# A change to a kernel

A Trainium2 kernel in raw Bass. Each change is traced through the code before it is run; then its result is given, and at the end why.

## The inputs

From the reference program:

~~~python
D_MODEL = 1024
BATCH = 1
SEQ = 512
DEPTH = 1
HEAD_DIM = 64
SB_HEADS = 8
SB_WIDTH = SB_HEADS * HEAD_DIM
RW_HEADS = 8
RW_WIDTH = RW_HEADS * HEAD_DIM
DECAY_LORA = 64
ICLR_LORA = 64
GATE_LORA = 160
N_BRANCHES = 2
SHIFT_WIDTH = 3 * RW_WIDTH + DECAY_LORA + ICLR_LORA + GATE_LORA
IN_COLS = 3 * SB_WIDTH + SHIFT_WIDTH + N_BRANCHES * D_MODEL
N_GROUPS = 4
EXPERTS_PER_GROUP = 8
N_EXPERTS = N_GROUPS * EXPERTS_PER_GROUP
TOP_K_IN_GROUP = 2
D_EXPERT = 512
Q_BLOCK = 128
NORM_EPS = 1e-6
GN_EPS = 64e-5
L2_EPS = 1e-12
kernel_name = 'hybrid_stickbreak_rwkv7_hmoe_block'
_drawn_inputs = setup_inputs
def setup_inputs(seed: int = 0) -> dict:
    key = jax.random.key(seed)
    ks = jax.random.split(key, 32)
    f32 = jnp.float32
    L = DEPTH
    def nrm(k, shape, scale):
        return jax.random.normal(k, shape, f32) * scale
    return {
        'x': nrm(ks[0], (BATCH, SEQ, D_MODEL), 1.0),
        'c': nrm(ks[1], (BATCH, D_MODEL), 1.0),
        'w_mod': nrm(ks[2], (L, D_MODEL, 6 * D_MODEL), 0.5 * D_MODEL ** -0.5),
        'b_mod': nrm(ks[3], (L, 6 * D_MODEL), 0.01),
        'norm_gains': 1.0 + nrm(ks[4], (L, 4, D_MODEL), 0.02),
        'w_in': nrm(ks[5], (L, D_MODEL, IN_COLS), D_MODEL ** -0.5),
        'gate_bias': nrm(ks[6], (L, N_BRANCHES * D_MODEL), 0.01),
        'shift_mu': jax.random.uniform(ks[7], (L, SHIFT_WIDTH), f32),
        'w0': nrm(ks[8], (L, RW_WIDTH), 0.5),
        'w_decay_up': nrm(ks[9], (L, DECAY_LORA, RW_WIDTH), 0.5 * DECAY_LORA ** -0.5),
        'a0': nrm(ks[10], (L, RW_WIDTH), 0.1),
        'w_iclr_up': nrm(ks[11], (L, ICLR_LORA, RW_WIDTH), ICLR_LORA ** -0.5),
        'w_gate_up': nrm(ks[12], (L, GATE_LORA, RW_WIDTH), GATE_LORA ** -0.5),
        'k_k': 0.85 + nrm(ks[13], (L, RW_WIDTH), 0.05),
        'k_a': 1.0 + nrm(ks[14], (L, RW_WIDTH), 0.05),
        'r_k': nrm(ks[15], (L, RW_HEADS, HEAD_DIM), 0.1),
        'lnx_w': 1.0 + nrm(ks[16], (L, RW_WIDTH), 0.02),
        'lnx_b': nrm(ks[17], (L, RW_WIDTH), 0.01),
        'w_o_sb': nrm(ks[18], (L, SB_WIDTH, D_MODEL), SB_WIDTH ** -0.5),
        'w_o_rw': nrm(ks[19], (L, RW_WIDTH, D_MODEL), RW_WIDTH ** -0.5),
        'w_out': nrm(ks[20], (L, D_MODEL, D_MODEL), D_MODEL ** -0.5),
        'w_group': nrm(ks[21], (L, D_MODEL, N_GROUPS), D_MODEL ** -0.5),
        'w_router': nrm(ks[22], (L, D_MODEL, N_EXPERTS), D_MODEL ** -0.5),
        'w_up1': nrm(ks[23], (L, N_EXPERTS, D_MODEL, D_EXPERT), D_MODEL ** -0.5),
        'w_up3': nrm(ks[24], (L, N_EXPERTS, D_MODEL, D_EXPERT), D_MODEL ** -0.5),
        'w_down': nrm(ks[25], (L, N_EXPERTS, D_EXPERT, D_MODEL), D_EXPERT ** -0.5),
    }
def setup_inputs(seed=0):
    import zlib
    import numpy as np
    out = dict(_drawn_inputs(seed))
    spreads = {}
    factors = {'gate_bias': 7.372, 'k_k': 4.407, 'lnx_w': 3.122, 'lnx_b': 8.0}
    for name, (base, spread) in spreads.items():
        noise = np.random.default_rng([zlib.crc32(name.encode()), seed]).standard_normal(out[name].shape)
        drawn = base * np.exp(spread * noise) if base else spread * noise
        out[name] = __import__('jax').numpy.asarray(drawn.astype(out[name].dtype))
    for name, factor in factors.items():
        out[name] = (out[name] * factor).astype(out[name].dtype)
    return out
~~~

## The kernel

This version passes the check below. Parts that the changes do not touch are left out, as marked.

~~~python
from contextlib import ExitStack
import numpy as np
import concourse.bass as bass
from concourse import mybir
F32 = mybir.dt.float32
F32R = mybir.dt.float32r
I32 = mybir.dt.int32
ALU = mybir.AluOpType
ACT = mybir.ActivationFunctionType
AX = mybir.AxisListType.X
P = 128
T = 512
D = 1024
KD = D // P
NT = T // P
# ... lines 16 to 21 left out
E = 32
EG = 8
NG = 4
CAP = 64
NSET = 3
LOOPED = 30
MAXO = 18
LAST = LOOPED + MAXO
MAXB = LAST + E - LOOPED
# ... lines 31 to 91 left out
def build(nc, x, c, w_mod, b_mod, gains, w_in, gate_bias, shift_mu, w0, w_decay_up, a0, w_iclr_up, w_gate_up,
# ... lines 93 to 95 left out
    with ctx:
        def sb(name, shape, dt=F32):
            return ctx.enter_context(nc.sbuf_tensor(name, shape, dt))
        def sem(name):
            return ctx.enter_context(nc.semaphore(name))
# ... lines 101 to 105 left out
        with (nc.sbuf_tensor("results", [P, D], F32R) as yo, nc.sbuf_tensor("key_rows", [P, 2, T], F32) as key_rows,
              nc.sbuf_tensor("key_diagonals", [P, 2, NT, P], F32) as key_diag):
            pass
        h_lo_first = sb("h_lower_first", [P, 6, T], F32R)
        with (nc.sbuf_tensor("w_upper", [P, 3, KD, P], F32R) as w_hi, nc.sbuf_tensor("h_lower_last", [P, 2, T], F32R) as h_lo_last,
              nc.sbuf_tensor("w_lower1", [P, 4096], F32R) as w_lo1, nc.sbuf_tensor("w_lower2", [P, 4096], F32R) as w_lo2,
              nc.sbuf_tensor("between0", [P, 6 * 2048], F32), nc.sbuf_tensor("wo1_lower", [P, KD, T], F32R) as wo1_lower,
              nc.sbuf_tensor("between1", [P, 7 * 2048], F32), nc.sbuf_tensor("h_upper", [P, KD, T], F32R) as h_hi):
            pass
        with nc.sbuf_tensor("m_lower", [P, KD, T], F32R) as m_lower:
            pass
        with (nc.sbuf_tensor("over0", [P, 4096], F32), nc.sbuf_tensor("wo0_lower", [P, KD, 512], F32R) as wo0_lower,
              nc.sbuf_tensor("over1", [P, 4096 + 1024], F32), nc.sbuf_tensor("m_upper0", [P, 6, 512], F32R) as m_upper0,
              nc.sbuf_tensor("over2", [P, 7 * 2048], F32), nc.sbuf_tensor("wo0_upper0", [P, 4, 512], F32R) as wo0_upper0,
              nc.sbuf_tensor("over3", [P, 2048], F32), nc.sbuf_tensor("wo0_upper1", [P, 4, 512], F32R) as wo0_upper1,
              nc.sbuf_tensor("over4", [P, 2048], F32), nc.sbuf_tensor("m_upper1", [P, 2, 512], F32R) as m_upper1,
              nc.sbuf_tensor("over5", [P, 3072], F32), nc.sbuf_tensor("wo1_upper", [P, KD, 512], F32R) as wo1_upper):
            pass
        with (nc.sbuf_tensor("on0", [P, 3 * 4096 + 2 * 2048], F32), nc.sbuf_tensor("orw_upper0", [P, 2, D], F32R) as orw_upper0,
              nc.sbuf_tensor("on1", [P, 5 * 2048], F32), nc.sbuf_tensor("orw_upper1", [P, 2, D], F32R) as orw_upper1,
              nc.sbuf_tensor("on2", [P, 2048], F32), nc.sbuf_tensor("y_lower", [P, FT, T], F32R) as y_lo,
              nc.sbuf_tensor("on3", [P, 3 * 2048], F32), nc.sbuf_tensor("orw_lower1", [P, 2, D], F32R) as orw_lower1):
            pass
        ring = sb("ring", [P, 3, 4096])
        with nc.sbuf_tensor("below", [P, 10 * 2048], F32), nc.sbuf_tensor("sp_parts", [P, 4, ZW], F32R) as sp_parts:
            pass
        with nc.sbuf_tensor("under_back", [P, 12 * 2048 + 512], F32), nc.sbuf_tensor("back", [P, NSET, T], F32R) as back:
# ... lines 133 to 145 left out
        idx_i = sb("idx_i", [CAP, MAXB], I32)
        idx_now = sb("idx_now", [CAP, NSET], I32)
        nblk_i = sb("nblk_i", [1, 24], I32)
        ps = ctx.enter_context(nc.psum_tensor("ps", [P, 8, 512], F32))
# ... lines 150 to 153 left out
        def V(name, i=None, n=1):
            a, w = PAR[name]
            return par[:, a:a + w] if i is None else par[:, a + i:a + i + n]
# ... lines 157 to 208 left out
        eset_down = [(ring[:, 2, 0:2048], ring[:, 2, 2048:4096]), (S(6, 1), S(7, 1)), (S(2, 1), S(5, 1))]
        hrow = [S(14, 1)[0:CAP, 0:D], S(14, 1)[0:CAP, D:2 * D], S(13, 1)[0:CAP, D:2 * D]]
        hgT = S(12, 1)[:, 0:512].rearrange("p (k s) -> p k s", k=KD)
        sil, hid, hidT = (S(13, 1)[:, 256 * i:256 * i + 256] for i in range(3))
        acc = x1
        x1_rows = [S(i)[:, 0:D] for i in (0, 1, 15, 16)]
        route2 = ST[:, :, :].rearrange("p b n -> p (b n)")
# ... lines 216 to 221 stand in the diff
            q, o = k // 4, 512 * (k % 4)
            first, step = ((8, 2), (0, 15))[u - 1]
            return arena[:, first + q:first + q + step + 1:step, o:o + 512]
        row_out = raw[:, :, :].rearrange("p a n -> p (a n)")[:, 0:D]
        rsc = S(12, 1)
        selb = S(13, 1)[:, 0:2 * NT * MAXB].rearrange("p (c t b) -> p c t b", c=2, t=NT)
        ovb = S(13, 1)[:, 400:400 + MAXO * E].rearrange("p (m e) -> p m e", e=E)
        def rview(a, n, t):
            return rsc[:, a:a + n].rearrange("p (t n) -> p t n", t=t)
        fin_sq = S(2)[:, 0:D]
# ... lines 232 to 270 left out
        y_done, rstd1, x1_ready, rstd2, x1T_done, x1T_evac = (sem(n) for n in (
            "y_done", "rstd1", "x1_ready", "rstd2", "x1T_done", "x1T_evac"))
        half_squared = sem("half_squared")
        h2_moved, table_ready = sem("h2_moved"), sem("table_ready")
        logit_done, gsum_ready, oh_ready, rank_done, factor_ready, table_done, route_ready = (sem(n) for n in (
            "logit_done", "gsum_ready", "oh_ready", "rank_done", "factor_ready", "table_done", "route_ready"))
        w_in_sem = [[sem(f"expert_w{m}_in{u}") for m in range(3)] for u in range(NSET)]
# ... lines 278 to 285 stand in the diff
        UP_BANK, DOWN_BANK = 2, 3
        BACK_BANK, FIN_BANK = (4, 6, 4, 6), (4, 6, 0, 2)
        fin_ss, fin_sum, fin_row, fin_rstd, first_ready, fin_ready = (sem(n) for n in (
            "fin_ss", "fin_sum", "fin_row", "fin_rstd", "first_ready", "fin_ready"))
        out_stored = sem("out_stored")
        N_SMALL = 1
# ... lines 292 to 318 left out
        before = {}
        for n, sl in enumerate(slot_of):
            shared = {1: (1, 3, 4), 3: (1, 3), 4: (1, 4)}.get(sl, (sl,))
            before[n] = max([i for i in range(n) if slot_of[i] in shared], default=None)
# ... lines 323 to 388 left out
        def _(sp):
# ... lines 390 to 427 left out
            first = lambda i, m: esrc[i][:, bass.ds(2, 1), 2048 * m:2048 * m + 2048].rearrange("p a n -> p (a n)")
            first_down = dn[:, bass.ds(2, 1), :, :].rearrange("p a k n -> p (a k) n")
            sp.wait_ge(x1_ready, 2 * NT)
            for m in range(2):
                sp.dma_start(eset_up[2][0][:, 2048 * m:2048 * m + 2048], first(0, m)).then_inc(w_in_sem[2][m], 16)
            sp.dma_start(eset_down[2][0], first_down[:, 0, :]).then_inc(w_in_sem[2][2], 16)
            sp.wait_ge(logit_done, NT)
            sp.wait_ge(h2_moved, 16 * NT)
            sp.wait_ge(hrow_in[0], 16)
            for m in range(2):
                sp.dma_start(eset_up[2][1][:, 2048 * m:2048 * m + 2048], first(1, m)).then_inc(w_in_sem[2][m], 16)
            sp.dma_start(eset_down[2][1], first_down[:, 1, :]).then_inc(w_in_sem[2][2], 16)
            with sp.Fori(0, LOOPED // NSET - 1) as it:
                for u in range(NSET):
                    sp.wait_ge(up_half, NSET * it + (u + 1))
                    load_expert(sp, u, 0, NSET * it + (NSET + u))
                    sp.wait_ge(up_done, NSET * it + (u + 1))
                    load_expert(sp, u, 1, NSET * it + (NSET + u))
                    sp.wait_ge(down_done, NSET * it + (u + 1))
                    load_expert(sp, u, 2, NSET * it + (NSET + u))
            sp.wait_ge(route_ready, 1)
            n_over = sp.value_load(nblk_i[0:1, 1:2], min_val=0, max_val=MAXO // NSET)
            with sp.If(n_over > 0):
                with sp.Fori(0, n_over) as it:
                    for u in range(NSET):
                        e = sp.value_load(nblk_i[0:1, bass.ds(NSET * it + 2 + u, 1)], min_val=0, max_val=E - 1)
                        sp.wait_ge(up_half, NSET * it + (LOOPED + u + 1 - NSET))
                        load_expert(sp, u, 0, e)
                        sp.wait_ge(up_done, NSET * it + (LOOPED + u + 1 - NSET))
                        load_expert(sp, u, 1, e)
                        sp.wait_ge(down_done, NSET * it + (LOOPED + u + 1 - NSET))
# ... lines 459 to 462 left out
            again = sp.value_load(nblk_i[0:1, 20:21], min_val=LOOPED // NSET - 1, max_val=(LOOPED + MAXO) // NSET - 1)
            for u in range(E - LOOPED):
                sp.wait_ge(up_half, NSET * again + (u + 1))
                sp.sem_inc(register_pass, 1)
                load_expert(sp, u, 0, LOOPED + u)
                sp.wait_ge(up_done, NSET * again + (u + 1))
                sp.sem_inc(register_pass, 1)
                load_expert(sp, u, 1, LOOPED + u)
                sp.wait_ge(down_done, NSET * again + (u + 1))
                sp.sem_inc(register_pass, 1)
                load_expert(sp, u, 2, LOOPED + u)
            sp.wait_ge(up_done, NSET * again + NSET)
            sp.sem_inc(register_pass, 1)
            for t in range(NT):
                sp.dma_start(x1_rows[t], h2_dram[P * t:P * t + P, :]).then_inc(h2_moved, 16)
            for t in range(NT):
                sp.wait_ge(*((first_ready, t + 1) if t < NT - 1 else (fin_ready, 1)))
                sp.dma_start(out[0, P * t:P * t + P, :], acc[:, t, :]).then_inc(out_stored, 16)
            sp.wait_ge(out_stored, 16 * NT)
        @block.gpsimd
        def _(pool):
# ... lines 484 to 525 left out
            pool.wait_ge(h2_moved, 16 * NT)
            pool.wait_ge(table_ready, 1)
# ... lines 528 to 533 left out
            pool.wait_ge(route_ready, 1)
            again = pool.value_load(nblk_i[0:1, 20:21], min_val=LOOPED // NSET - 1, max_val=(LOOPED + MAXO) // NSET - 1)
# ... lines 536 to 538 left out
            pool.wait_ge(table_ready, 2)
            nc.gpsimd.tensor_copy(w_now, w_slot[:, 0:NSET]).then_inc(w_now_ready, NSET)
            with pool.Fori(0, again) as it:
                for u in range(NSET):
                    pool.wait_ge(hg_done, NSET * it + (u + 1))
                    nc.gpsimd.tensor_copy(idx_now[:, u:u + 1], idx_i[:, bass.ds(NSET * it + (NSET + u), 1)]).then_inc(idx_link, 1)
                    pool.wait_ge(idx_link, NSET * it + (u + 1))
                    pool.sem_inc(register_pass, 1)
                    gather_rows(u, idx_now[:, u:u + 1])
                    pool.wait_ge(yo_ready, NSET * it + (u + 1))
                    nc.gpsimd.tensor_copy(w_now[:, u:u + 1], w_slot[:, bass.ds(NSET * it + (NSET + u), 1)]).then_inc(w_now_ready, 1)
            for u in range(E - LOOPED):
                pool.wait_ge(hg_done, NSET * again + (u + 1))
                pool.sem_inc(register_pass, 1)
# ... lines 553 to 560 stand in the diff
            def link(ins):
                links[0] += 1
                ins.then_inc(act_link, 1)
                act.wait_ge(act_link, links[0])
            A = nc.scalar.activation
            act.dma_start(V("c"), c.rearrange("o (p k) -> p (o k)", k=KD)).then_inc(params_in, 16)
            act.dma_start(cst[:, 0:NEARLY], consts[:, 0:NEARLY]).then_inc(consts_in, 16)
# ... lines 568 to 588 left out
            for t in range(NT):
                link(A(xn[:, t, :], xin[:, t, :], ACT.Square, accum_out=V("ss", t)))
            link(A(V("ss", 0, 4), V("ss", 0, 4), ACT.Ln, scale=1.0 / D, bias=eps_rms))
            A(V("rs", 8, 4), V("ss", 0, 4), ACT.Exp, scale=-0.5).then_inc(rstd0, 1)
            act.wait_ge(mod_done, 1)
            def weight_upper(n):
# ... lines 595 to 598 left out
                A(upper(n), chunk(name, KD)[:, ks, cols], ACT.Copy).then_inc(w_rounded, 1)
            weight_upper(0)
            weight_upper(1)
            for k in range(KD):
# ... lines 603 to 605 left out
                if k % 2 == 0:
                    act.wait_ge(xT_done, k + 1)
                    A(h_first[:, k, :], ps[:, X_BANK[k], :], ACT.Identity, scale=V("A1", k), bias=V("SH1", k)).then_inc(xT_even, 1)
# ... lines 609 to 611 left out
                A(h_hi[:, k, :], h_first[:, k, :], ACT.Copy).then_inc(h_rounded, 1)
# ... lines 613 to 621 left out
            for n in range(N_RW):
                if n >= 2:
                    act.wait_ge(shifted, n - 1)
                evac(raw[0:32 if n == 2 else P, n % 2, 1:T + 1], ACT.Copy)
# ... lines 626 to 635 left out
            for f in range(FT):
                evac(S4(s_g)[:, f, :], ACT.Copy)
            act.wait_ge(cum_ready, 1)
            A(S(s_P), S(s_cum), ACT.Exp, scale=-DECAY)
            A(S(s_Pi), S(s_cum), ACT.Exp, scale=DECAY)
            A(S(s_sig), S(s_sig), ACT.Exp, scale=-DECAY).then_inc(exps_ready, 1)
# ... lines 642 to 644 left out
            A(S(s_kk2), S(s_kk2), ACT.Exp, scale=-0.5).then_inc(rn_ready, 1)
            for f in range(FT):
                weight_upper(N_RW + 4 + f)
                evac(S4(s_q)[:, f, :], ACT.Copy, scale=HD ** -0.5)
            for f in range(FT):
                weight_upper(N_RW + 8 + f)
                evac(S4(s_ka)[:, f, :], ACT.Copy)
# ... lines 652 to 654 left out
            for n in range(0, 3 * NCH, 2):
# ... lines 656 to 659 left out
                A(dst[64:128, cc, :, :], src[:, :, 64:128], ACT.Copy).then_inc(tr_act, 1)
            act.wait_ge(lora_in, 16 * 5)
            A(tri_r[:, 0, :], K("ntri"), ACT.Copy)
            A(tri_r[:, 1, :], K("nones"), ACT.Copy).then_inc(lora_tri, 1)
# ... lines 664 to 672 left out
            def round_term(h):
                act.wait_ge(sp_masked, h + 1)
                A(sp_hi[h % 2], e_buf[h % 2], ACT.Copy).then_inc(sp_rounded, 1)
# ... lines 676 to 681 left out
            def values_out(p):
                act.wait_ge(av_all, 2 * p + 2)
                A(S4(s_q)[:, p, :], ps[:, 6, :], ACT.Copy).then_inc(ysb_ready, 1)
# ... lines 685 to 700 left out
            def w_out_of_psum(n):
# ... lines 702 to 706 left out
                A(by_parity(chk[s_W][:, n % FT]), ps[:, 0:2, 0:256].rearrange("p h (c t) -> p h c t", t=C),
                  ACT.Copy).then_inc(invw_evac, 1)
            def swap_halves(f):
# ... lines 710 to 712 left out
                A(turned(s_XT, 0), turned(s_W, HD), ACT.Copy).then_inc(invt_swap, 1)
            def output_evac(n):
# ... lines 715 to 717 left out
                A(osb[:, n % 2, :], ps[:, 2 + n % 2, :], ACT.Copy).then_inc(osb_evac, 1)
# ... lines 719 to 730 left out
            for b in range(4):
                act.wait_ge(hp_done, 2 * (b // 2) + 2)
                for f0 in range(2):
                    first = 4 * (b // 2) + (b + f0) % 2
                    A(tok[s_H][:, first:first + 3:2, f0::2, :],
                      ps[:, HP_BANK[b], :].rearrange("p (c f d) -> p c f d", c=2, f=FT)[:, :, f0::2, :],
                      ACT.Copy).then_inc(hp_evac, 1)
            act.wait_ge(modc_turned, 1)
            A(shift_row, ps[:, 3, P:P + NG + E], ACT.Copy)
            link(A(prow[0:32, :], ps[0:32, 3, 0:P], ACT.Copy))
# ... lines 741 to 744 left out
            for cc in range(NCH):
# ... lines 746 to 748 left out
                A(SAs[:, cc % 2, :].rearrange("p (g b v) -> p g b v", b=2, v=HD),
                  ps[:, 4:6, 256:384].rearrange("p b (g v) -> p g b v", v=HD), ACT.Copy).then_inc(sa_evac, 1)
                act.wait_ge(yc_done, cc + 1)
                for a in (0, HD):
                    A(S4(s_y)[a:a + HD, :, C * cc:C * cc + C],
                      ps[HD - a:2 * HD - a, 7 if cc % 2 else 0, 0:256].rearrange("p (f t) -> p f t", f=FT),
                      ACT.Copy).then_inc(yc_evac, 1)
# ... lines 756 to 760 left out
            for f in range(FT):
                act.wait_ge(yrw_mean, f + 1)
                A(S4(s_y2)[:, f, :], S4(s_y)[:, f, :], ACT.Square).then_inc(gn_sq, 1)
            for f in range(FT):
                act.wait_ge(gn_sqsum, f + 1)
                link(A(S4(s_y2)[:, f, :], ps[:, GN_BANK[4 + f], :], ACT.Ln, scale=1.0 / HD, bias=eps_gn))
                A(S4(s_y2)[:, f, :], S4(s_y2)[:, f, :], ACT.Exp, scale=-0.5).then_inc(gn_rstd, 1)
            for f in range(FT):
                act.wait_ge(yrw_ready, f + 1)
                A(y_hi[f], S4(s_y)[:, f, :], ACT.Copy).then_inc(h_rounded, 1)
# ... lines 771 to 773 left out
            def output_weight_upper(half, k):
                A(wo_hi[half][k], chunk(("WO1", "WO0")[half], KD)[:, k, :], ACT.Copy).then_inc(w_rounded, 1)
            arrived(act, "WO1")
            for k in range(KD):
                output_weight_upper(0, k)
                act.wait_ge(merged_ready, k + 1)
                A(m_hi[k], merged[:, k, :], ACT.Copy).then_inc(h_rounded, 1)
# ... lines 781 to 785 left out
            for t in range(NT):
                act.wait_ge(y_done, t + 1)
                link(A(squares[:, 0:512], ps[:, t, :], ACT.Square, accum_out=V("ss", t)))
                A(V("ss", t), V("ss", t), ACT.Identity, scale=1.0 / D, bias=eps_rms).then_inc(half_squared, 1)
            for t in range(NT):
                act.wait_ge(y_done, NT + t + 1)
                A(squares[:, 0:512], ps[:, 4 + t, :], ACT.Square, accum_out=V("ss", 4 + t)).then_inc(half_squared, 1)
                act.wait_ge(half_squared, NT + t + 1)
                link(A(V("ss", 4 + t), V("ss", 4 + t), ACT.Ln, scale=1.0 / D, bias=V("ss", t)))
                A(V("rs", 4 + t), V("ss", 4 + t), ACT.Exp, scale=-0.5).then_inc(rstd1, 1)
                act.wait_ge(x1_ready, 2 * t + 2)
                if t == NT - 1:
                    act.wait_ge(x1T_done, NT + 1)
                    A(hT[:, 0:4, P * t:P * t + P], ps[:, 2, :].rearrange("p (k t) -> p k t", k=4), ACT.Copy).then_inc(x1T_evac, 1)
                link(A(squares, x1[:, t, :], ACT.Square, accum_out=V("ss", 8 + t)))
                link(A(V("ss", 8 + t), V("ss", 8 + t), ACT.Ln, scale=1.0 / D, bias=eps_rms))
                A(V("rs", 8 + t), V("ss", 8 + t), ACT.Exp, scale=-0.5).then_inc(rstd2, 1)
                if t < NT - 1:
                    act.wait_ge(x1T_done, t + 1)
                    A(hT[:, :, P * t:P * t + P], psf[:, 1024 * (t % 2):1024 * (t % 2) + D].rearrange("p (k t) -> p k t", k=KD),
                      ACT.Copy).then_inc(x1T_evac, 1)
                act.wait_ge(rstd2, t + 1)
                if t >= 2:
                    act.wait_ge(h2_moved, 16 * t)
                link(A(h2tok[:, t % 2, :], x1[:, t, :], ACT.Copy, scale=V("rs", 8 + t)))
                act.dma_start(h2_dram[P * t:P * t + P, :], h2tok[:, t % 2, :]).then_inc(h2_moved, 16)
            act.wait_ge(oh_ready, 2)
            A(rt[:, 16:32], rt[:, 0:16], ACT.Exp)
            A(rt[:, 36:40], rt[:, 32:36], ACT.Exp).then_inc(gsum_ready, 1)
            act.wait_ge(route_ready, 1)
            nc.scalar.preload_act_table_set("silu_and_others")
            again = act.value_load(nblk_i[0:1, 20:21], min_val=LOOPED // NSET - 1, max_val=(LOOPED + MAXO) // NSET - 1)
            def expert_act(blocks, weight):
                act.wait_ge(up_done, blocks)
                A(sil, ps[:, UP_BANK, 0:256], ACT.Silu).then_inc(sil_ready, 1)
                act.wait_ge(down_done, blocks)
                for a, h in ((0, 0), (HD, 512)):
                    last = A(yo[a:a + HD, h:h + 512], ps[a:a + HD, DOWN_BANK, :], ACT.Copy, scale=weight[a:a + HD, :])
                last.then_inc(yo_upper, 1)
            for u in range(NSET):
                if u == 0:
                    act.wait_ge(w_now_ready, NSET)
                expert_act(u + 1, w_now[:, u:u + 1])
            with act.Fori(0, again) as it:
                for u in range(NSET):
# ... lines 831 to 848 stand in the diff
        def _(dve):
            links = [0]
            def link(ins):
                links[0] += 1
                ins.then_inc(dve_link, 1)
                dve.wait_ge(dve_link, links[0])
            TT, TS, STT, CP = (nc.vector.tensor_tensor, nc.vector.tensor_scalar, nc.vector.scalar_tensor_tensor,
                               nc.vector.tensor_copy)
# ... lines 857 to 863 left out
            def mod_rows_out(j):
                dve.wait_ge(mod_done, j + 1)
                row, half = EARLY[j] // 2, EARLY[j] % 2
                CP(acc_e[:, row, 512 * half:512 * half + 512], ps[:, 5 + j % 2, :]).then_inc(acc_ready, 1)
            def late_steps(j, ks):
                acc, src = acc_l[j], chunk(f"MOD{4 + j}", KD)
                if ks[0] == 0:
                    arrived(dve, f"MOD{4 + j}")
                for k in ks:
                    if k == 0:
                        ins = TS(acc, src[:, k, :], V("silc", 0), None, ALU.mult)
                    else:
                        ins = STT(acc, src[:, k, :], V("silc", k), acc, ALU.mult, ALU.add)
# ... lines 877 to 887 left out
            for t in range(NT):
                TS(xn[:, t, :], xin[:, t, :], V("rs", 8 + t), None, ALU.mult).then_inc(xn_ready, 1)
            mod_rows_out(0)
            dve.wait_ge(rows_turned, 1)
            CP(par[:, 0:NROW], ps[:, 7, P:P + NROW])
            CP(par[:, PAR["bmod"][0]:PAR["bmod"][0] + 3 * KD], ps[:, 7, 2 * P:2 * P + 3 * KD]).then_inc(par_ready, 1)
            mod_rows_out(1)
            dve.wait_ge(par_ready, 1)
            def modulation_columns(half):
# ... lines 897 to 900 left out
                STT(V("A1", at, 4), V("A1", at, 4), 1.0, V("g0", at, 4), ALU.add, ALU.mult).then_inc(modcol_ready, 1)
# ... lines 902 to 923 left out
            for n, (m, dst, r_) in enumerate(order):
# ... lines 925 to 929 left out
                STT(dst, dst, V("mu", m)[0:r_, :], b[:, 1:T + 1], ALU.mult, ALU.add).then_inc(shifted, 1)
# ... lines 931 to 984 left out
            for n in range(1, 3 * NCH, 2):
# ... lines 986 to 989 left out
                CP(dst[64:128, cc, :, :], src[:, :, 64:128]).then_inc(tr_dve, 1)
            dve.wait_ge(tr_done, 3 * NCH)
            for p in range(NH // 2):
                if p >= 1:
                    dve.wait_ge(av_all, 2 * p)
                for i in range(2):
                    dve.wait_ge(log_ready, 2 * p + i + 1)
                    STT(e_buf[i], z_of[i], 0.0, l_buf[i], ALU.max, ALU.add).then_inc(sp_ready, 1)
# ... lines 998 to 1004 left out
            for j in range(NH):
                dve.wait_ge(lcol_done, j + 1)
                TT(own[:, j % 4], ps[:, LATE_BANK[j], :].rearrange("p (q n) -> p q n", q=4),
                   K("ident").rearrange("p (o n) -> p o n", o=1).broadcast_to((P, 4, P)), ALU.mult).then_inc(lcol_evac, 1)
# ... lines 1009 to 1057 left out
            for cc in range(NCH):
                if cc == 0:
                    dve.wait_ge(hp_evac, 8)
                    CP(Zs[:, :], tok[s_H][:, 0, :, :].rearrange("p f v -> p (f v)")).then_inc(zc_evac, 1)
# ... lines 1062 to 1066 left out
                if cc < NCH - 1:
                    if cc == 0:
                        dve.wait_ge(st_done, 1)
                        CP(ST[:, 1, :], ps[:, 6, 0:256]).then_inc(st_evac, 1)
# ... lines 1071 to 1077 left out
            for f in range(FT):
                dve.wait_ge(gn_sum, f + 1)
                STT(S4(s_y)[:, f, :], ps[:, GN_BANK[f], :], -1.0 / HD, S4(s_y)[:, f, :], ALU.mult, ALU.add).then_inc(yrw_mean, 1)
            for f in range(FT):
# ... lines 1082 to 1085 left out
                STT(y, y, V("lnb", f), S4(s_g)[:, f, :], ALU.add, ALU.mult).then_inc(yrw_ready, 1)
# ... lines 1087 to 1109 left out
            ident3 = K("ident").rearrange("p (o q) -> p o q", o=1)
            io = K("iota64").rearrange("p (o n) -> p o n", o=1)
            o1 = lambda a: a.rearrange("p (t o) -> p t o", o=1)
            R = rview
            ohg, tmg = R(144, 16, 4), R(160, 16, 4)
            gmax, i_g, m1, m2, i1, i2 = (o1(rt[:, a:a + 4]) for a in (40, 44, 48, 52, 56, 60))
            ml, tme, oh1, oh2, oh = (R(a, 128, 4) for a in (176, 304, 432, 560, 688))
            def logits_out(t):
                dve.wait_ge(logit_done, t + 1)
                return STT(logits[:, t, :], ps[:, 4 + t, 0:NG + E], V("rs", 8 + t), shift_row, ALU.mult, ALU.add)
            def choose(t0):
                t1 = t0 + 2
                of = lambda a: a[:, t0:t1]
                def first_max(vals, n, mx, oh_, tmp, idx):
                    link(TT(of(tmp), of(vals), bc(of(mx), n), ALU.is_lt))
                    link(STT(of(tmp), of(tmp), 64.0, io[:, :, 0:n].broadcast_to((P, 2, n)), ALU.mult, ALU.add))
                    link(nc.vector.tensor_reduce(of(idx), of(tmp), AX, ALU.min))
                    link(TT(of(oh_), io[:, :, 0:n].broadcast_to((P, 2, n)), bc(of(idx), n), ALU.is_equal))
# ... lines 1128 to 1130 left out
                og = of(ohg).rearrange("p t (g o) -> p t g o", o=1).broadcast_to((P, 2, NG, EG))
# ... lines 1132 to 1137 left out
                link(STT(of(ml), of(oh1), -2 * BIG, of(ml), ALU.mult, ALU.add))
                link(nc.vector.tensor_reduce(of(m2), of(ml), AX, ALU.max))
                first_max(ml, E, m2, oh2, tme, i2)
                link(TT(of(o1(rt[:, 32:36])), of(m2), of(m1), ALU.subtract))
                TT(of(oh), of(oh1), of(oh2), ALU.add).then_inc(oh_ready, 1)
            for t in range(NT):
# ... lines 1144 to 1152 left out
                STT(x1[:, t, 512:1024], y_late[:, t, :], V("rs", 4 + t), x1[:, t, 512:1024], ALU.mult, ALU.add).then_inc(x1_ready, 1)
                STT(x1[:, t, 0:512], y, V("rs", 4 + t), x1[:, t, 0:512], ALU.mult, ALU.add).then_inc(x1_ready, 1)
            dve.wait_ge(x1T_done, NT)
            CP(hT[:, 4:KD, P * (NT - 1):P * NT], ps[:, 3, :].rearrange("p (k t) -> p k t", k=4)).then_inc(x1T_evac, 1)
# ... lines 1157 to 1163 left out
            STT(turn.rearrange("p (c t) -> p c t", c=2), i_g.rearrange("p t o -> p o t").broadcast_to((P, 2, NT)), -float(EG),
                i12.rearrange("p (c t) -> p c t", c=2), ALU.mult, ALU.add)
            link(TS(place, i12, float(LOOPED), float(MAXO), ALU.is_ge, ALU.mult))
# ... lines 1167 to 1171 left out
            link(TT(cmp7, cnt.rearrange("p (o e) -> p o e", o=1).broadcast_to((P, 7, E)),
                    K("m64")[:, 1:8].rearrange("p (m o) -> p m o", o=1).broadcast_to((P, 7, E)), ALU.is_gt))
            link(nc.vector.tensor_reduce(nov.rearrange("p (e o) -> p e o", o=1), cmp7.rearrange("p m e -> p e m"), AX, ALU.add))
            link(nc.vector.tensor_tensor_scan(ends, K("ones")[:, 0:E], nov, float(LOOPED), ALU.mult, ALU.add))
# ... lines 1176 to 1178 left out
            rk_, bs_, q_, blk_, rr = (rt[:, 200 + N2 * a:200 + N2 * a + N2] for a in range(5))
            by_choice = lambda a: a.rearrange("p (c t) e -> p c (t e)", c=2)
            link(TT(by_choice(tm12), rk_all.rearrange("p (o n) -> p o n", o=1).broadcast_to((P, 2, NT * E)),
                    by_choice(oh12), ALU.mult))
            link(nc.vector.tensor_reduce(o1(rk_), tm12, AX, ALU.add))
            link(TT(tm12, oh12, base.rearrange("p (o e) -> p o e", o=1).broadcast_to((P, N2, E)), ALU.mult))
            link(nc.vector.tensor_reduce(o1(bs_), tm12, AX, ALU.add))
            c7 = R(944, 7 * N2, N2)
            link(TT(c7, o1(rk_).broadcast_to((P, N2, 7)),
                    K("m64")[:, 1:8].rearrange("p (o m) -> p o m", o=1).broadcast_to((P, N2, 7)), ALU.is_ge))
            link(nc.vector.tensor_reduce(o1(q_), c7, AX, ALU.add))
            link(STT(blk_, bs_, -1.0, q_, ALU.add, ALU.add))
            link(TT(blk_, blk_, place, ALU.subtract))
            link(STT(blk_, q_, 0.0, blk_, ALU.is_gt, ALU.mult))
            TT(blk_, blk_, place, ALU.add)
            link(STT(rk_, turn, 2.0, rk_, ALU.mult, ALU.add))
            link(STT(rr, q_, -float(CAP), rk_, ALU.mult, ALU.add))
            link(TS(turn, rr, float(CAP), -float(CAP), ALU.is_ge, ALU.mult))
            link(TT(rr, rr, turn, ALU.add))
            TT(R(1168, 512, N2), io[:, :, 0:CAP].broadcast_to((P, N2, CAP)), o1(rr).broadcast_to((P, N2, CAP)), ALU.is_equal)
            ohb = selb.rearrange("p c t b -> p (c t) b")
            for i in range(N2):
                TS(ohb[:, i, :], K("iota64")[:, 0:MAXB], blk_[:, i:i + 1], K("dest")[:, i:i + 1], ALU.is_equal, ALU.mult).then_inc(factor_ready, 1)
            dve.wait_ge(table_done, 1)
            second, where = rt[:, 300:300 + MAXB], rt[:, 360:360 + MAXB]
# ... lines 1204 to 1209 stand in the diff
            over_e = rt[0:1, 260:260 + MAXO]
            link(nc.vector.tensor_reduce(over_e.rearrange("p (m o) -> p m o", o=1), ov[0:1], AX, ALU.add))
            link(TS(over_e, over_e, float(E - 1), None, ALU.min))
            link(CP(nblk_i[0:1, 2:2 + MAXO], over_e))
            lt6 = rt[0:1, 280:280 + MAXO // NSET]
            link(TT(lt6, K("blk18")[0:1, 0:MAXO:NSET], ends[0:1, E - 1:E].broadcast_to((1, MAXO // NSET)), ALU.is_lt))
            link(nc.vector.tensor_reduce(rt[0:1, 288:289], lt6, AX, ALU.add))
# ... lines 1217 to 1226 stand in the diff
            link(STT(rt[:, 68:72], rt[:, 36:40], 1.0, rt[:, 64:68], ALU.add, ALU.mult))
            link(nc.vector.reciprocal(routf[:, 0:4], rt[:, 68:72]))
            link(TT(routf[:, 4:8], routf[:, 0:4], rt[:, 36:40], ALU.mult))
            nc.vector.reciprocal(std2, V("rs", 8, NT))
            ohw = selw.rearrange("p c t b -> p (c t) b")
            for i in range(N2):
                TS(ohw[:, i, :], K("iota64")[:, 0:MAXB], blk_[:, i:i + 1], routf[:, i:i + 1], ALU.is_equal, ALU.mult).then_inc(factor_ready, 1)
            CP(slot_key, K("slot")[:, 0:NSET]).then_inc(back_step, 1)
            dve.wait_ge(route_ready, 1)
            again = dve.value_load(nblk_i[0:1, 20:21], min_val=LOOPED // NSET - 1, max_val=(LOOPED + MAXO) // NSET - 1)
            def rows_turned_in(count):
                dve.wait_ge(hg_done, count)
# ... lines 1239 to 1249 stand in the diff
                    o = HD - a
                    last = STT(yo[o:o + HD, h:h + 512], ps[a:a + HD, DOWN_BANK, :], weight[a:a + HD, :],
                               yo[a:a + HD, h:h + 512].bitcast(F32), ALU.mult, ALU.subtract)
                last.then_inc(yo_ready, 1)
            turn_steps = 2 * NSET + 1
            def back_rows(u, turn):
                b, slot = back[:, u, :], slot_key[:, u:u + 1]
# ... lines 1257 to 1260 left out
                STT(b, key_rows[:, 1, :], slot, b.bitcast(F32), ALU.is_equal, ALU.add).then_inc(back_step, 1)
                if u == NSET - 1:
                    dve.wait_ge(back_step, turn_steps * turn + turn_steps)
                    TS(slot_key, slot_key, float(NSET * CAP), None, ALU.add).then_inc(back_step, 1)
            def expert_dve(before, rows, weight, first=False, last=False):
                if not first:
                    add_back(0, NT * before - 3)
                    add_back(1, NT * before - 2)
                rows()
                dve.wait_ge(sil_ready, before + 1)
# ... lines 1271 to 1276 stand in the diff
                    add_back(2, NT * before - 1)
# ... lines 1278 to 1288 stand in the diff
                expert_dve(u, lambda: back_rows(u, 0), w_now[:, u:u + 1], first=(u == 0))
            with dve.Fori(0, again) as it:
                for u in range(NSET):
                    expert_dve(NSET * it + (NSET + u), lambda: back_rows(u, it + 1), w_now[:, u:u + 1])
            def back_rows_last(u):
                b, slot = back[:, u, :], K("slot")[:, NSET + u:NSET + u + 1]
                link(TS(b, key_rows[:, 0, :], slot, None, ALU.is_equal))
                STT(b, key_rows[:, 1, :], slot, b.bitcast(F32), ALU.is_equal, ALU.add)
            for u in range(E - LOOPED):
                expert_dve(NSET * again + (NSET + u), lambda: back_rows_last(u), w_slot[:, LAST + u:LAST + u + 1],
                           last=(u == E - LOOPED - 1))
# ... lines 1300 to 1309 stand in the diff
            last_added(2)
            scaled_row(1).then_inc(fin_row, 1)
# ... lines 1312 to 1319 stand in the diff
            ident = K("ident")
            pe.wait_ge(consts_in, 16)
            def mod_rows(i):
                w = chunk(f"MOD{EARLY[i]}", KD)
                arrived(pe, f"MOD{EARLY[i]}")
                if i >= 2:
# ... lines 1326 to 1734 left out
            oh = rview(688, 128, 4)
            def ranks(t0):
                pe.wait_ge(oh_ready, t0 // 2 + 1)
                mm(ps[:, 4, E * t0:E * (t0 + 2)], K("before"), oh[:, t0:t0 + 2, :], start=(t0 == 0), stop=False, skip_group_check=True)
                for q in (t0, t0 + 1):
                    last = mm(ps[:, 4, E * (q + 1):E * (NT + 1)].rearrange("p (t e) -> p t e", e=E), K("ones"),
                              oh[:, q:q + 1, :].broadcast_to((P, NT - q, E)), start=False, stop=(q == NT - 1), skip_group_check=True)
# ... lines 1742 to 1745 left out
            for ch in range(2):
                ohr = rview(1168 + 256 * ch, 256, 4)
                for t in range(NT):
                    pe.wait_ge(factor_ready, NT * ch + t + 1)
                    for hf in range(2):
                        last = mm(ps[64 * hf:64 * hf + 64, 3, 0:MAXB], ohr[:, t, :], selb[:, ch, t, :], start=(ch == 0 and t == 0),
                                  stop=(ch == 1 and t == NT - 1))
            last.then_inc(table_done, 1)
            idle_products(2)
            def turn_rows(u, count):
                pe.wait_ge(hrow_in[u], count * 16)
                pe.sem_inc(register_pass, 1)
                hv = hrow[u].rearrange("p (q k) -> p k q", k=KD)
                for k in range(KD):
                    last = tr(ps[:, 0, CAP * k:CAP * k + CAP], hv[:, k, :], ident[0:CAP, 0:CAP])
                last.then_inc(hg_done, 1)
# ... lines 1762 to 1765 left out
            def expert_up(u, it, before):
                pe.wait_ge(hg_ready, NSET * it + (u + 1))
                pe.wait_ge(w_in_sem[u][0], it * 32 + 32)
                for k in range(KD):
                    if k == KD // 2:
                        last.then_inc(up_half, 1)
                        if before is not None:
                            pe.wait_ge(yo_ready, before)
                            pe.wait_ge(back_added, NT * before - 3)
                            for t in range(2):
                                send_back((u - 1) % NSET, t, BACK_BANK[t]).then_inc(back_done, 1)
                        pe.wait_ge(w_in_sem[u][1], it * 32 + 32)
                    for hf in range(2):
                        last = mm(ps[64 * hf:64 * hf + 64, UP_BANK, :].rearrange("p (m n) -> p m n", m=2), hgT[:, k, :],
                                  up_pair(u, k)[:, :, 256 * hf:256 * hf + 256], start=(k == 0), stop=(k == KD - 1))
                last.then_inc(up_done, 1)
            def expert_down(u, it, before):
                pe.wait_ge(hid_ready, NSET * it + (u + 1))
# ... lines 1784 to 1786 left out
                if before is not None:
                    pe.wait_ge(back_added, NT * before - 1)
                    for t in (2, 3):
                        send_back((u - 1) % NSET, t, BACK_BANK[t]).then_inc(back_done, 1)
                pe.wait_ge(ht_ready, NSET * it + (u + 1))
                pe.wait_ge(w_in_sem[u][2], it * down_in(u) + down_in(u))
                hv2 = hidT.rearrange("p (j h s) -> p j h s", j=2, h=2)
                for k in range(4):
                    wd = eset_down[u][k // 2].rearrange("p (k n) -> p k n", k=2)
                    for hf in range(2):
                        last = mm(ps[64 * hf:64 * hf + 64, DOWN_BANK, :], hv2[:, k % 2, k // 2, :],
# ... lines 1798 to 1824 stand in the diff
            expert(0, again + 1, NSET * again + NSET)
            expert(1, again + 1, NSET * again + (NSET + 1), last=True)
            pe.wait_ge(yo_ready, NSET * again + (NSET + 2))
            pe.wait_ge(back_added, NT * NSET * again + (NT * (NSET + 1) + 1))
            pe.sem_inc(register_pass, 1)
            for t in range(NT):
                send_back(1, t, FIN_BANK[t]).then_inc(fin_sum, 1)
# ... lines 1832 to 1849 left out
~~~

## The check

Each version is built for the chip and then run in the instruction-level simulator with its race detector on. The run must end, and the outputs must be finite and agree with the reference within bounds. A version can fail by a data race, a semaphore race, a deadlock, NaN or inf, wrong values, a read of memory that it has not written, or a refusal by the build. The simulator fills memory that was never written with NaN and refuses most reads of bytes that still belong to an earlier tile.

## Change 1, to the kernel above

~~~diff
--- before.py
+++ after.py
@@ -216,6 +216,10 @@
         key, w_slot, w_now, std2 = route2[:, 0:2 * NT], route2[:, 8:8 + MAXB], route2[:, 64:64 + NSET], route2[:, 72:72 + NT]
         slot_key = route2[:, 80:80 + NSET]
         selw = SAs[:, :, :].rearrange("p b n -> p (b n)")[:, 0:2 * NT * MAXB].rearrange("p (c t b) -> p c t b", c=2, t=NT)
+        def two_banks(a):
+            return a.rearrange("p (h n) -> p h n", h=2)
+        def whole(t):
+            return ps[:, FIN_BANK[t]:FIN_BANK[t] + 2, :]
         def up_pair(u, k):
             if u == 0:
                 return ring[:, 0:2, 512 * k:512 * k + 512]
@@ -278,8 +282,8 @@
         up_half = sem("up_half")
         zeroed, idx_link = sem("zeroed"), sem("idx_link")
         w_now_ready, back_step = sem("w_now_ready"), sem("back_step")
-        back_done, back_added, yo_upper, x1_back = (sem(n) for n in (
-            "back_done", "back_added", "yo_upper", "x1_back"))
+        back_done, back_added, yo_upper = (sem(n) for n in (
+            "back_done", "back_added", "yo_upper"))
         hg_done, hg_ready, up_done, sil_ready, hid_ready, ht_done, ht_ready, down_done, yo_ready = (sem(n) for n in (
             "hg_done", "hg_ready", "up_done", "sil_ready", "hid_ready", "ht_done", "ht_ready", "down_done", "yo_ready"))
         hrow_in = [sem(f"hrow_in{u}") for u in range(NSET)]
@@ -553,8 +557,8 @@
                 gather_rows(u, idx_i[:, LAST + u:LAST + u + 1])
             for t in range(NT - 1):
                 pool.wait_ge(fin_row, t + 1)
-                pool.wait_ge(x1_back, t + 1)
-                nc.gpsimd.tensor_tensor(acc[:, t, :], acc[:, t, :], x1_rows[t], ALU.add).then_inc(first_ready, 1)
+                pool.wait_ge(h2_moved, 2 * 16 * NT)
+                nc.gpsimd.scalar_tensor_tensor(acc[:, t, :], x1_rows[t], std2[:, t:t + 1], acc[:, t, :], ALU.mult, ALU.add).then_inc(first_ready, 1)
         @block.scalar
         def _(act):
             links = [0]
@@ -831,18 +835,13 @@
                     act.wait_ge(w_now_ready, NSET * it + (NSET + u + 1))
                     expert_act(NSET * it + (NSET + u + 1), w_now[:, u:u + 1])
             expert_act(NSET * again + (NSET + 1), w_slot[:, LAST:LAST + 1])
-            act.wait_ge(h2_moved, 2 * 16 * NT)
-            for t in range(2):
-                A(x1_rows[t], x1_rows[t], ACT.Copy, scale=std2[:, t:t + 1]).then_inc(x1_back, 1)
             expert_act(NSET * again + (NSET + 2), w_slot[:, LAST + 1:LAST + 2])
             nc.scalar.preload_act_table_set("natural_log_exp_and_others")
             def square_sum(t):
                 act.wait_ge(fin_ss, t + 1)
-                link(A(fin_sq, acc[:, t, :], ACT.Square, accum_out=V("ss", 12 + t)))
+                link(A(two_banks(fin_sq), whole(t), ACT.Square, accum_out=V("ss", 12 + t)))
                 link(A(V("ss", 12 + t), V("ss", 12 + t), ACT.Ln, scale=1.0 / D, bias=eps_rms))
                 A(V("rs", 12 + t), V("ss", 12 + t), ACT.Exp, scale=-0.5).then_inc(fin_rstd, 1)
-            for t in range(2, NT):
-                A(x1_rows[t], x1_rows[t], ACT.Copy, scale=std2[:, t:t + 1]).then_inc(x1_back, 1)
             for t in range(NT):
                 square_sum(t)
         @block.vector
@@ -1204,6 +1203,10 @@
             link(TS(where, ps[:, 3, 0:MAXB], float(NOWHERE), None, ALU.add))
             link(TS(second, where, float(T), -float(T), ALU.is_ge, ALU.mult))
             TT(idx_i[:, :], where[0:CAP], second[0:CAP], ALU.add).then_inc(table_ready, 1)
+            link(STT(key, blk_, float(CAP), rr, ALU.mult, ALU.add))
+            for c in range(2):
+                TT(key_diag[:, c], ident3.broadcast_to((P, NT, P)), o1(key[:, NT * c:NT * c + NT]).broadcast_to((P, NT, P)),
+                   ALU.mult).then_inc(factor_ready, 1)
             ov = ovb
             b18 = K("blk18")[0:1, :].rearrange("p (m o) -> p m o", o=1).broadcast_to((1, MAXO, E))
             link(TT(ov[0:1], ends[0:1].rearrange("p (o e) -> p o e", o=1).broadcast_to((1, MAXO, E)), b18, ALU.is_le))
@@ -1217,10 +1220,6 @@
             link(CP(nblk_i[0:1, 1:2], rt[0:1, 288:289]))
             link(TS(nblk_i[0:1, 0:1], rt[0:1, 288:289], float(LOOPED // NSET), None, ALU.add))
             TS(nblk_i[0:1, 20:21], rt[0:1, 288:289], float(LOOPED // NSET - 1), None, ALU.add).then_inc(route_ready, 1)
-            link(STT(key, blk_, float(CAP), rr, ALU.mult, ALU.add))
-            for c in range(2):
-                TT(key_diag[:, c], ident3.broadcast_to((P, NT, P)), o1(key[:, NT * c:NT * c + NT]).broadcast_to((P, NT, P)),
-                   ALU.mult).then_inc(factor_ready, 1)
             dve.wait_ge(gsum_ready, 1)
             gs = o1(rt[:, 64:68])
             link(nc.vector.tensor_reduce(gs, rt[:, 16:32].rearrange("p (t n) -> p t n", t=NT), AX, ALU.add))
@@ -1239,11 +1238,9 @@
                 for k in range(KD):
                     last = TS(hgT[:, k, :], ps[:, 0, CAP * k:CAP * k + CAP], V("A1", k), V("SH1", k), ALU.mult, ALU.add)
                 last.then_inc(hg_ready, 1)
-            def two(a):
-                return a.rearrange("p (h n) -> p h n", h=2)
             def add_back(t, sent):
                 dve.wait_ge(back_done, sent)
-                TT(two(acc[:, t, :]), two(acc[:, t, :]), ps[:, BACK_BANK[t]:BACK_BANK[t] + 2, :], ALU.add).then_inc(back_added, 1)
+                TT(two_banks(acc[:, t, :]), two_banks(acc[:, t, :]), ps[:, BACK_BANK[t]:BACK_BANK[t] + 2, :], ALU.add).then_inc(back_added, 1)
             def yo_lower(blocks, weight):
                 dve.wait_ge(yo_upper, blocks)
                 for a, h in ((0, 0), (HD, 512)):
@@ -1271,6 +1268,10 @@
                 TT(hid, sil, ps[:, UP_BANK, 256:512], ALU.mult).then_inc(hid_ready, 1)
                 dve.wait_ge(ht_done, before + 1)
                 CP(hidT, ps[:, 1, 0:256]).then_inc(ht_ready, 1)
+                if first:
+                    dve.wait_ge(table_done, 3)
+                    CP(w_slot, ps[:, BACK_BANK[0], 0:MAXB]).then_inc(table_ready, 1)
+                    dve.wait_ge(table_ready, 2)
                 if not last:
                     rows_turned_in(before + 2)
                 if not first:
@@ -1278,11 +1279,8 @@
                     add_back(3, NT * before)
                 yo_lower(before + 1, weight)
             rows_turned_in(1)
-            dve.wait_ge(table_done, 3)
+            dve.wait_ge(table_done, 2)
             CP(key_rows[:, :, :], ps[:, BACK_BANK[1]:BACK_BANK[1] + 2, :]).then_inc(back_added, 1)
-            dve.wait_ge(table_done, 2)
-            CP(w_slot, ps[:, BACK_BANK[0], 0:MAXB]).then_inc(table_ready, 1)
-            dve.wait_ge(table_ready, 2)
             dve.wait_ge(back_added, 1)
             dve.wait_ge(zeroed, 2)
             for u in range(NSET):
@@ -1300,10 +1298,10 @@
             row2 = row_out.rearrange("p (h n) -> p h n", h=2)
             def last_added(t):
                 dve.wait_ge(fin_sum, t + 1)
-                TT(two(acc[:, t, :]), two(acc[:, t, :]), ps[:, FIN_BANK[t]:FIN_BANK[t] + 2, :], ALU.add).then_inc(fin_ss, 1)
+                TT(whole(t), two_banks(acc[:, t, :]), whole(t), ALU.add).then_inc(fin_ss, 1)
             def scaled_row(t):
                 dve.wait_ge(fin_rstd, t + 1)
-                return STT(two(acc[:, t, :]), two(acc[:, t, :]), V("rs", 12 + t), row2, ALU.mult, ALU.mult)
+                return STT(two_banks(acc[:, t, :]), whole(t), V("rs", 12 + t), row2, ALU.mult, ALU.mult)
             last_added(0)
             last_added(1)
             scaled_row(0).then_inc(fin_row, 1)
@@ -1312,8 +1310,8 @@
             last_added(3)
             scaled_row(2).then_inc(fin_row, 1)
             link(scaled_row(3))
-            dve.wait_ge(x1_back, NT)
-            TT(acc[:, 3, :], acc[:, 3, :], x1_rows[3], ALU.add).then_inc(fin_ready, 1)
+            dve.wait_ge(h2_moved, 2 * 16 * NT)
+            STT(acc[:, 3, :], x1_rows[3], std2[:, 3:4], acc[:, 3, :], ALU.mult, ALU.add).then_inc(fin_ready, 1)
         @block.tensor
         def _(pe):
             mm, tr = nc.tensor.matmul, nc.tensor.transpose
@@ -1798,27 +1796,30 @@
                                   wd[:, k % 2, 512 * hf:512 * hf + 512], start=(k == 0), stop=(k == 3))
                 last.then_inc(down_done, 1)
             for c in range(2):
-                ohr = rview(1168 + 256 * c, 256, 4)
-                for t in range(NT):
-                    pe.wait_ge(factor_ready, 2 * NT + 2 + NT * c + t + 1)
-                    for hf in range(2):
-                        last = mm(ps[64 * hf:64 * hf + 64, BACK_BANK[0], 0:MAXB], ohr[:, t, :], selw[:, c, t, :], start=(c == 0 and t == 0),
-                                  stop=(c == 1 and t == NT - 1))
-            last.then_inc(table_done, 1)
-            turn_rows(0, 1)
-            for c in range(2):
                 pe.wait_ge(factor_ready, 2 * NT + c + 1)
                 last = mm(ps[:, BACK_BANK[1] + c, :], K("ones"), key_diag[:, c].rearrange("p t q -> p (t q)"), start=True, stop=True)
             last.then_inc(table_done, 1)
-            pe.wait_ge(route_ready, 1)
-            again = pe.value_load(nblk_i[0:1, 20:21], min_val=LOOPED // NSET - 1, max_val=(LOOPED + MAXO) // NSET - 1)
+            def slot_weights():
+                for c in range(2):
+                    ohr = rview(1168 + 256 * c, 256, 4)
+                    for t in range(NT):
+                        pe.wait_ge(factor_ready, 2 * NT + 2 + NT * c + t + 1)
+                        for hf in range(2):
+                            last = mm(ps[64 * hf:64 * hf + 64, BACK_BANK[0], 0:MAXB], ohr[:, t, :], selw[:, c, t, :],
+                                      start=(c == 0 and t == 0), stop=(c == 1 and t == NT - 1))
+                last.then_inc(table_done, 1)
+            turn_rows(0, 1)
             def expert(u, turn, before, last=False):
                 expert_up(u, turn, before)
+                if before is None:
+                    slot_weights()
                 if not last:
                     turn_rows((u + 1) % NSET, turn + (1 if u + 1 < NSET else 2))
                 expert_down(u, turn, before)
             for u in range(NSET):
                 expert(u, 0, u if u else None)
+            pe.wait_ge(route_ready, 1)
+            again = pe.value_load(nblk_i[0:1, 20:21], min_val=LOOPED // NSET - 1, max_val=(LOOPED + MAXO) // NSET - 1)
             with pe.Fori(0, again) as it:
                 for u in range(NSET):
                     expert(u, it + 1, NSET * it + (NSET + u))
~~~

### Trace

1. The hunks in order.
- Helpers `two_banks` and `whole(t)` are added; `whole(t)` views banks `FIN_BANK[t]`, `FIN_BANK[t]+1`, so (4,5), (6,7), (0,1), (2,3).
- Semaphore `x1_back` is dropped.
- Pool's final add waits `h2_moved` 128 and becomes a `scalar_tensor_tensor` with `std2`.
- ACT loses its four scaling copies of `x1_rows`, and `square_sum` reads PSUM.
- DVE builds `key` and `key_diag` earlier, before `ov`.
- `two` is renamed to `two_banks` in `add_back`.
- The copy of `w_slot` out of bank 4, with its `table_ready` increment, moves into `expert_dve` under `first`. The wait before `key_rows` becomes `table_done` 2.
- `last_added` writes PSUM and `scaled_row` reads it. Row 3 ends in an STT with `std2`.
- PE makes the key products first (`table_done` 2). `slot_weights` moves inside expert 0 (`table_done` 3). The `route_ready` wait and `value_load` move after the first three experts.

2. Does every wait on `x1_back` disappear with its increments? The increments were the two ACT loops, both removed. The waits were Pool's `pool.wait_ge(x1_back, t + 1)` and DVE's `dve.wait_ge(x1_back, NT)`, both replaced. The printed text names it nowhere else.

3. The early `key`: `link(STT(key, blk_, float(CAP), rr, ...))` needs `blk_` and `rr`. `rr` is closed by `link(TT(rr, rr, turn, ALU.add))`. `blk_` is written by `TT(blk_, blk_, place, ALU.add)`, followed by several linked instructions. The `factor_ready` count is 8 from the `ohb` loop, then 9 and 10 from `key_diag`, then 11 to 18 from `ohw`. PE waits 2*NT+c+1 = 9 and 10, and 2*NT+2+NT*c+t+1 = 11 to 18. The counts agree.
Between the old and the new place of the `key_diag` writes DVE has no cross-engine wait, only links, so the move drops no ordering against another engine.

4. `table_done`: the rank tables give 1, the key products 2, `slot_weights` 3. DVE reads `key_rows` from banks 6 and 7 after `dve.wait_ge(table_done, 2)`, and bank 4 after 3. Those values suit the PE order.

5. The moved `w_slot` copy: who waits for it? `table_ready` gets 1 from the `idx_i` instruction and 2 from `CP(w_slot, ...)`. Pool says `pool.wait_ge(table_ready, 2)` and then `tensor_copy(w_now, w_slot[:, 0:NSET]).then_inc(w_now_ready, NSET)`. So `w_now_ready` reaches 3 only after DVE's copy. The other printed increments of `w_now_ready` stand later, in Pool's `Fori`.

6. Who waits for `w_now_ready` 3? ACT, in the printed lines the diff leaves alone:
`if u == 0: act.wait_ge(w_now_ready, NSET)`, then `expert_act(u + 1, w_now[:, u:u + 1])`.
The wait comes before the whole call. Inside, `act.wait_ge(up_done, blocks)` and `A(sil, ..., ACT.Silu).then_inc(sil_ready, 1)` come first, and the weight is only used later in the scaled copy to `yo`. Hence `sil_ready` cannot become 1 before `w_now_ready` is 3.

7. Where does DVE stand when it would copy `w_slot`? By hand for `expert_dve(0, ..., first=True)` with `before` = 0:
- `add_back` is skipped and `rows()` runs.
- `dve.wait_ge(sil_ready, 1)`.
- `TT(hid, ...)` increments `hid_ready`.
- `dve.wait_ge(ht_done, 1)`, then `CP(hidT, ...)`.
- Only then comes `if first:` with `dve.wait_ge(table_done, 3)` and `CP(w_slot, ...).then_inc(table_ready, 1)`.
So the copy lies behind `sil_ready` 1 on DVE's own stream.

8. Does that close a cycle? ACT's Silu waits for `w_now_ready` 3; that waits for Pool's copy, which waits for `table_ready` 2; that waits for DVE's `CP(w_slot)`, which waits for `sil_ready` 1; and that is the Silu. In the kernel before the change the copy stood ahead of the expert loop, behind `table_done` and not behind `sil_ready`, so nothing looped back. Could another increment break it? The only printed increments of `sil_ready` are in `expert_act`, all after that ACT wait, and `table_ready` has just the two. Unseen Pool lines 528 to 533 and 536 to 538 precede `wait_ge(table_ready, 2)`, but no printed line hints at an increment there.

9. What do the other engines do then? PE finishes `expert_up(0)` (DVE's `rows_turned_in(1)` gave `hg_ready` 1), runs `slot_weights` on `factor_ready` 11 to 18, raises `table_done` to 3, and turns the rows of set 1. Then `expert_down` stops at `pe.wait_ge(hid_ready, 1)`. SP stops in its loop at `down_done` 1. All engines are parked, with no schedule in which one moves.

10. The remaining places. `last_added` as `TT(whole(t), two_banks(acc), whole(t))` has one PSUM tensor input and an fp32 PSUM output, which the Trainium skill on PSUM permits (at most one tensor input from PSUM for VectorE). `scaled_row` reads PSUM and `row2` in SBUF, again one.

11. Bank sharing at the end: ACT's Square of `whole(t)` follows `fin_ss` t+1, and DVE's `scaled_row(t)` follows `fin_rstd` t+1, so the two never share a bank at once. `fin_sum` orders PE before `last_added(t)`. This closes.

12. Pool's `scalar_tensor_tensor` has only SBUF operands: `x1_rows`, `std2`, `acc`. The Trainium skill's bar on GpSimd is PSUM, which is not touched here. Whether the builder accepts that instruction on this engine the Trainium skill does not say; this leaves a small chance of a refusal. `std2` is written by DVE before the experts, and Pool's `fin_row` wait comes after it in DVE's stream. `h2_moved` is 64 from ACT plus 64 from SP, so 128 means all landed.

13. PE without `route_ready` before expert 0: Silu still follows ACT's own `wait_ge(route_ready, 1)`, so `sil` (`S(13)` 0:256) is not written under live `selb` or `ov` work. `ohr` at columns 1168 to 1680 of `S(12)` is clear of `hgT` at 0 to 512. These close.

14. Weighing: the cycle of steps 5 to 8 is met at the first expert on every schedule, long before the tail changes run. The only rival that would come earlier is a build refusal of Pool's new instruction, which nothing printed supports. The forecast is a hang: ACT on `w_now_ready`, Pool on `table_ready` 2, DVE on `sil_ready` 1.

Verdict before the run: it deadlocks (chance of passing: 3 in 100).

### Result

The version was refused by the build.

~~~text
ValueError: I-691: Engine Pool is invalid for TensorScalarPtr instruction. Must be DVE. A scalar_tensor_tensor runs only on the Vector engine (DVE), and the compiler refuses the program. Use nc.vector.scalar_tensor_tensor
  line 1848, in kernel: build(nc, *args)
  line 486, in build: @block.gpsimd
  line 561, in _: nc.gpsimd.scalar_tensor_tensor(acc[:, t, :], x1_rows[t], std2[:, t:t + 1], acc[:, t, :], ALU.mult, ALU.add).then_inc(first_ready, 1)
~~~

## Trying a fix

The message refuses line 561, `nc.gpsimd.scalar_tensor_tensor`: Pool is invalid for that instruction, and only DVE may run it. The change put it there to replace ACT's scaling copies; step 12 left this open. Pool already runs `tensor_tensor`, so a product with `std2` broadcast along the row, then the add, keeps the work on Pool. The add reads what the product wrote, so it needs a completion wait; `x1_back` returns as Pool's own link. DVE's row 3 may stay an STT. The refusal hid the cycle of steps 5 to 8, mended too: ACT's `w_now_ready` wait need only precede the scaled copies, so it goes behind the first Silu. Moving DVE's `CP(w_slot, ...)` ahead of `sil_ready` would also serve, but would give up the late copy.

~~~diff
--- before.py
+++ after.py
@@ -283,6 +283,6 @@
         zeroed, idx_link = sem("zeroed"), sem("idx_link")
         w_now_ready, back_step = sem("w_now_ready"), sem("back_step")
-        back_done, back_added, yo_upper = (sem(n) for n in (
-            "back_done", "back_added", "yo_upper"))
+        back_done, back_added, yo_upper, x1_back = (sem(n) for n in (
+            "back_done", "back_added", "yo_upper", "x1_back"))
         hg_done, hg_ready, up_done, sil_ready, hid_ready, ht_done, ht_ready, down_done, yo_ready = (sem(n) for n in (
             "hg_done", "hg_ready", "up_done", "sil_ready", "hid_ready", "ht_done", "ht_ready", "down_done", "yo_ready"))
@@ -557,7 +557,9 @@
                 gather_rows(u, idx_i[:, LAST + u:LAST + u + 1])
             for t in range(NT - 1):
+                pool.wait_ge(h2_moved, 2 * 16 * NT)
+                nc.gpsimd.tensor_tensor(x1_rows[t], x1_rows[t], std2[:, t:t + 1].broadcast_to((P, D)), ALU.mult).then_inc(x1_back, 1)
                 pool.wait_ge(fin_row, t + 1)
-                pool.wait_ge(h2_moved, 2 * 16 * NT)
-                nc.gpsimd.scalar_tensor_tensor(acc[:, t, :], x1_rows[t], std2[:, t:t + 1], acc[:, t, :], ALU.mult, ALU.add).then_inc(first_ready, 1)
+                pool.wait_ge(x1_back, t + 1)
+                nc.gpsimd.tensor_tensor(acc[:, t, :], acc[:, t, :], x1_rows[t], ALU.add).then_inc(first_ready, 1)
         @block.scalar
         def _(act):
@@ -820,7 +822,9 @@
             nc.scalar.preload_act_table_set("silu_and_others")
             again = act.value_load(nblk_i[0:1, 20:21], min_val=LOOPED // NSET - 1, max_val=(LOOPED + MAXO) // NSET - 1)
-            def expert_act(blocks, weight):
+            def expert_act(blocks, weight, first=False):
                 act.wait_ge(up_done, blocks)
                 A(sil, ps[:, UP_BANK, 0:256], ACT.Silu).then_inc(sil_ready, 1)
+                if first:
+                    act.wait_ge(w_now_ready, NSET)
                 act.wait_ge(down_done, blocks)
                 for a, h in ((0, 0), (HD, 512)):
@@ -828,7 +832,5 @@
                 last.then_inc(yo_upper, 1)
             for u in range(NSET):
-                if u == 0:
-                    act.wait_ge(w_now_ready, NSET)
-                expert_act(u + 1, w_now[:, u:u + 1])
+                expert_act(u + 1, w_now[:, u:u + 1], first=(u == 0))
             with act.Fori(0, again) as it:
                 for u in range(NSET):
~~~

Pool keeps only an instruction kind that it already runs, and `x1_back` counts 1 to 3 on Pool alone. With Silu ahead of the `w_now_ready` wait, `hid_ready`, `ht_done` and the `w_slot` copy can follow, and Pool then releases ACT's scaled copies. New risks are the broadcast operand on Pool and unseen lines whose order leaned on the old places of the `table_done` products. Passing is more likely than not. Chance of passing: 76 in 100.

The patched version passed the check.

The run confirms that the build accepts the broadcast `tensor_tensor` on Pool and that both mends together pass; the patched version was not run on a chip. No run tested the moved `w_now_ready` wait alone. The patch cures the refusal. It gives up the fused instruction: Pool makes two passes, rewrites `x1_rows` for rows 0 to 2, and keeps `x1_back`. Those rows could instead take DVE's STT, like row 3.

## Why change 1 failed

The deciding rule is the builder's, as its message gives it: an instruction must be one that its engine may run, wherever its operands lie. Before the change Pool ran only the plain addition there, and ACT did the scaling.

The second fault is read from the code, since the refused version never ran: a wait must not stand ahead of an instruction that the awaited increment itself depends on. Before the change the `w_slot` copy stood ahead of the expert loop, so ACT's early wait depended on no Silu.

On a chip. The build refuses this version, so no program exists and nothing reaches a chip.

The trace in hindsight. Step 12 went wrong. It checked that the operands lie in SBUF and when they are ready, and left legality as "a small chance of a refusal"; step 14 then said "nothing printed supports" one. The printed code gave a warning but no proof: the other `scalar_tensor_tensor` calls shown are DVE's, through `STT`, and the compute shown on Pool is `tensor_copy` and `tensor_tensor`. A refusal by the build comes before any hang, so step 14's forecast of a hang was wrong and the open question deserved more weight.

The cycle of steps 5 to 8 stands as read, though the failing version never ran to show it. The patched version does not have it, because `expert_act` there waits for `w_now_ready` only after the first Silu.

To carry over. When a change gives an engine another kind of instruction, such as `scalar_tensor_tensor` on Pool, check that the engine accepts that instruction at all, besides checking the memory of its operands; a refusal by the build comes before any deadlock found further on.
